# A change to a kernel

A Trainium2 kernel in raw Bass. Each change is traced through the code before it is run; then its result is given, and at the end why.

## The inputs

From the reference program:

~~~python
D_MODEL = 1024
BATCH = 1
SEQ = 256
DEPTH = 2
CHUNK = 64
HEAD_DIM = 64
D_POOL = D_MODEL // 4
POOL_WINDOWS = (2, 4, 8, 16)
N_POOL_GROUPS = len(POOL_WINDOWS)
POOL_GROUP = D_POOL // N_POOL_GROUPS
D_CHUNK = 3 * D_MODEL // 8
N_CHUNK_HEADS = D_CHUNK // HEAD_DIM
LEFT_CHUNKS = 8
BAND = (LEFT_CHUNKS + 1) * CHUNK
REL_CLIP = 128
D_SB = D_MODEL - D_POOL - D_CHUNK
N_SB_HEADS = D_SB // HEAD_DIM
SB_BLOCK = 128
D_IN = D_POOL + 3 * D_CHUNK + 3 * D_SB
D_FF = ((8 * D_MODEL // 3 + 127) // 128) * 128
N_EXPERTS = 8
TOP_K = 2
D_FF_EXPERT = D_FF
N_DENSE = (DEPTH + 1) // 2
N_MOE = DEPTH // 2
ALPHA = (2.0 * DEPTH) ** 0.25
BETA = (8.0 * DEPTH) ** -0.25
LN_EPS = 1e-5
RMS_EPS = 1e-6
NEG_INF = -1e30
DEPTH_2 = 4
N_MIXERS = 3
ROT_DIM = HEAD_DIM // 4
ROPE_THETA = 500000.0
NORM_EPS = 1e-6
D_FF_2 = 4 * D_MODEL
DIFF_HEADS = D_MODEL // (2 * HEAD_DIM)
DIFF_QK_WIDTH = DIFF_HEADS * 2 * HEAD_DIM
DIFF_V_DIM = 2 * HEAD_DIM
DENSE_Q_BLOCK = 128
MOBA_BLOCK = 256
def setup_inputs(seed=0):
    out = dict(first_inputs(seed))
    for name, value in second_inputs(seed + 1).items():
        if name != "x":
            out[name + "_2"] = value
    return out
def setup_inputs(seed=0):
    import zlib
    import numpy as np
    out = dict(_drawn_inputs(seed))
    spreads = {}
    factors = {'pool_scale': 3.129,
     'mlp_norm_g_2': 3.296,
     'diff_lam_q2_2': 4.708,
     'diff_subln_g_2': 3.842,
     'swa_b_in_2': 26.092,
     'swa_sinks_2': 18.114,
     'final_norm_g_2': 7.827}
    for name, (base, spread) in spreads.items():
        noise = np.random.default_rng([zlib.crc32(name.encode()), seed]).standard_normal(out[name].shape)
        drawn = base * np.exp(spread * noise) if base else spread * noise
        out[name] = __import__('jax').numpy.asarray(drawn.astype(out[name].dtype))
    for name, factor in factors.items():
        out[name] = (out[name] * factor).astype(out[name].dtype)
    return out
~~~

## The kernel

This version passes the check below. Parts that the changes do not touch are left out, as marked.

~~~python
import math
from contextlib import ExitStack
import concourse.bass as bass
from concourse import mybir
F32 = mybir.dt.float32
F32R = mybir.dt.float32r
I32 = mybir.dt.int32
U32 = mybir.dt.uint32
ALU = mybir.AluOpType
ACT = mybir.ActivationFunctionType
AX = mybir.AxisListType
P = 128
S, D = 256, 1024
NT = S // P
KT = D // P
HD = 64
D_POOL, D_CHUNK, D_SB = 256, 384, 384
# ... lines 18 to 21 left out
LN_EPS, RMS_EPS, NORM_EPS = 1e-5, 1e-6, 1e-6
# ... lines 23 to 25 left out
HYB, DIFF, MOBA, SWA = range(4)
KIND = [HYB, HYB, DIFF, MOBA, SWA, DIFF]
NL = len(KIND)
NSOFT = {HYB: 6, DIFF: 16, MOBA: 16, SWA: 16}
NSTICK = {HYB: 6, DIFF: 0, MOBA: 0, SWA: 0}
VW = {HYB: 64, DIFF: 128, MOBA: 64, SWA: 64}
OGRP = {HYB: 3, DIFF: 2, MOBA: 4, SWA: 4}
# ... lines 33 to 42 left out
WIDTHS = {HYB: [512] * 5 + [256], DIFF: [512] * 8, MOBA: [512] * 8, SWA: [512] * 8}
NG = len(WIDTHS[HYB])
NR, NH = 6, 4
def before(per_layer):
    return [sum(per_layer[:l]) for l in range(len(per_layer) + 1)]
EV0 = before([2 * len(CHUNKS[k]) for k in KIND])
SOFT0 = before([NSOFT[k] for k in KIND])
STICK0 = before([NSTICK[k] for k in KIND])
HEAD0 = before([NSOFT[k] + NSTICK[k] for k in KIND])
OG0 = before([(NSOFT[k] + NSTICK[k]) // OGRP[k] for k in KIND])
ROPE0 = before([len(ROPES[k]) for k in KIND])
# ... lines 54 to 62 stand in the diff
    def __init__(self):
        self.n = 0
        self.used = [0] * NR
        self.freed = []
        self.proj, self.out, self.gate, self.up, self.down = [], [], [], [], []
        for l in range(NL):
            k = KIND[l]
            self.proj.append([self.take(w // 256, ("proj_done", proj_at(l, c, 1)))
                              for c, (_, w) in enumerate(CHUNKS[k])])
# ... lines 72 to 100 left out
    def take(self, n, last=None):
# ... lines 102 to 112 left out
PLAN = Plan()
NU = PLAN.n
LAST_UNIT = [u for l in range(NL) for u in (PLAN.out[l][-1], PLAN.down[l][max(PLAN.down[l])][-1])]
C_ID, C_TRI, C_ONE, C_FLIP = 0, 128, 256, 384
C_CAUSAL, C_CHUNK, C_WINDOW, C_STRICT, C_STRICTNEG = (512 + 384 * i for i in range(5))
C_IOTA = 512 + 384 * 5
C_INV = C_IOTA + 8
C_HALF = C_INV + 8
# ... lines 121 to 126 stand in the diff
    with ExitStack() as ctx:
        def sb(name, shape, dt=F32, scope=ctx):
            return scope.enter_context(nc.sbuf_tensor(name, shape, dt))
        def sem(name):
            return ctx.enter_context(nc.semaphore(name))
        with ExitStack() as loads:
            raw = [sb(f"raw{s}", [P, 2048], scope=loads) for s in range(NR)]
        wlo = [sb(f"wlo{s}", [P, 2048], F32R) for s in range(NR)]
        whi = [sb(f"whi{s}", [P, 2048], F32R) for s in range(NH)]
        xt_hi = sb("xt_hi", [P, KT, S], F32R)
        xt_lo = sb("xt_lo", [P, KT, S], F32R)
# ... lines 138 to 147 left out
        cos_sin = sb("cos_sin", [P, 2, NT, 8])
        router_w = sb("router_w", [P, KT, N_EXP])
# ... lines 150 to 156 stand in the diff
        nmx = sb("nmx", [P, NT, 16])
        sums = sb("sums", [P, NT, 16])
        esink = sb("esink", [P, NT, 16])
        rinv = sb("rinv", [P, NT, 16])
        sq = sb("sq", [P, NT, 8])
# ... lines 162 to 171 left out
        with ExitStack() as mix:
# ... lines 173 to 188 left out
            with ExitStack() as hyb:
                toep = sb("toep", [P, 6, S], scope=hyb)
                h_mix = sb("h_mix", [P, NT, 2560], scope=hyb)
# ... lines 192 to 214 left out
        bank = [ctx.enter_context(nc.psum_tensor(f"bank{i}", [P, 512], F32)) for i in range(8)]
        ident = cst[:, C_ID:C_ID + P]
# ... lines 217 to 219 left out
        loaded = [sem(f"raw_loaded{s}") for s in range(NR)]
        hi_ready = [sem(f"hi_ready{s}") for s in range(NR)]
        lo_ready = [sem(f"lo_ready{s}") for s in range(NR)]
        used = [sem(f"unit_used{s}") for s in range(NR)]
# ... lines 224 to 241 left out
        nat_ready = sem("natural_ready")
        turned = sem("turned")
        t_hi, t_lo = sem("t_hi"), sem("t_lo")
        proj_done, proj_ev = sem("proj_done"), sem("proj_evacuated")
        acc_done = sem("acc_done")
# ... lines 247 to 252 left out
        pt_done, pt_ready = sem("pt_done"), sem("pt_ready")
        pv_done, o_read = sem("pv_done"), sem("o_read")
# ... lines 255 to 261 stand in the diff
        rope_arg, rope_sin = sem("rope_arg"), sem("rope_sin")
        router_hi_s, router_lo_s = sem("router_hi_ready"), sem("router_lo_ready")
# ... lines 264 to 280 left out
        def wait_used(engine, u):
            name, value = PLAN.freed[u]
            engine.wait_ge({"used": used[u % NR], "proj_done": proj_done, "gate_done": gate_done,
# ... lines 284 to 307 left out
            return bank[(6 if KIND[l] == HYB else 2) + t]
        def nat_cols(h, g, t):
# ... lines 310 to 315 stand in the diff
        def late_parts(l):
            return 4 * LATE[KIND[l]]
# ... lines 318 to 338 left out
        def rotate(engine, link, parts, tmp_at):
            at, todo = 0, []
# ... lines 341 to 358 left out
        def _(sp):
            sp.dma_start(cst[:, 0:P], A["cst"][:, 0:P]).then_inc(ident_loaded, 16)
# ... lines 361 to 378 left out
            next_gain = [0]
            def load_gains(n):
                for _ in range(n):
                    u = next_gain[0]
                    if u >= 3:
                        sp.wait_ge(gain_used, u - 2)
                    sp.dma_start(gain[u % 3][:], gains[u].partition_broadcast(P)).then_inc(gain_loaded[u % 3], 16)
                    next_gain[0] += 1
            def small():
                sp.dma_start(rel_in[:], A["rel_bias"].rearrange("l h n -> (l h) n")).then_inc(got["rel"], 16)
                sp.dma_start(pool_scale[:], A["pool_scale"].partition_broadcast(P)).then_inc(got["pool_scale"], 16)
                sp.dma_start(pos_i[:], A["positions_2"][0].rearrange("(t p) -> p t", p=P),
                             allow_slow_non_contiguous=True).then_inc(got["pos"], 16)
                for i, n in enumerate(("diff_lam_q1_2", "diff_lam_k1_2", "diff_lam_q2_2", "diff_lam_k2_2")):
                    if i:
                        sp.wait_ge(got["lam"], 16 * i)
                    sp.dma_start(lam_in[:, i], A[n].partition_broadcast(P)).then_inc(got["lam"], 16)
                sp.dma_start(subg[:], A["diff_subln_g_2"].partition_broadcast(P)).then_inc(got["subg"], 16)
                sp.dma_start(router_w[:], A["moe_router"][0].rearrange("(k p) e -> p k e", p=P)).then_inc(
                    got["router"], 16)
                sp.dma_start(sinks[:], A["swa_sinks_2"][0].partition_broadcast(P)).then_inc(got["sinks"], 16)
# ... lines 400 to 402 left out
            def load_pool_m():
                sp.dma_start(pool_m[:], A["pool_m"]).then_inc(got["pool_m"], 16)
# ... lines 405 to 420 left out
            def load_experts():
# ... lines 422 to 426 left out
                for g in range(n + 2):
# ... lines 428 to 434 stand in the diff
                        load_gains(3)
                    if g >= 2:
                        load_rows(PLAN.down[1][g - 2], A["moe_wd"][0][(g - 2) // NG], (g - 2) % NG * 512)
            for l in range(NL):
                for c, (col, width) in enumerate(CHUNKS[KIND[l]]):
                    load_cols(PLAN.proj[l][c], w_in[l], col, width)
                    if l == 0 and c == 1:
                        load_pool_m()
                        sp.dma_start(pool_w[:], A["pool_w"].rearrange("l g c d -> c l g d")).then_inc(
                            got["pool_w"], 16)
                    if l == 0 and c == 2:
                        sp.dma_start(cst[:, P:], A["cst"][:, P:]).then_inc(cst_loaded, 16)
                        small()
                    if c == (2 if KIND[l] == SWA else 3):
                        if l == 1:
                            load_pool_m()
# ... lines 451 to 457 stand in the diff
                    sp.wait_ge(rel_done, 2)
                    sp.dma_start(bias_scratch, rel_rev[:]).then_inc(rel_stored, 16)
                    sp.wait_ge(rel_stored, 16)
# ... lines 461 to 466 left out
            for t in range(NT):
                sp.wait_ge(y_done, t + 1)
                sp.dma_start(out[0, t * P:(t + 1) * P, :], y[:, t]).then_inc(stored, 16)
            sp.wait_ge(stored, 16 * NT)
        @block.gpsimd
        def _(pool):
            pool.wait_ge(cst_loaded, 16)
            done = [0]
            def roots(n):
                for _ in range(n):
                    r = done[0]
                    w = ROOTS[r]
                    pool.wait_ge(var_ready, r + 1)
                    pool.tensor_tensor(rstd[:, r % 8, 0:w], var[:, r % 8, 0:w], cst[:, C_HALF:C_HALF + w],
                                       ALU.pow).then_inc(root_ready, 1)
# ... lines 482 to 487 stand in the diff
                        pool.wait_ge(pv_done, SOFT0[l] + NSOFT[KIND[l]] + b - 1)
                    pool.tensor_tensor(zm[:, b % 2], zs[:, b % 2], cst[:, C_STRICTNEG:C_STRICTNEG + 384],
                                       ALU.add).then_inc(zm_ready, 1)
            chain = [0]
            def link(ins):
                chain[0] += 1
                ins.then_inc(pchain, 1)
                pool.wait_ge(pchain, chain[0])
            for l in range(NL):
                if KIND[l] != HYB:
                    roots(2)
                if KIND[l] == SWA:
# ... lines 500 to 503 left out
                roots({HYB: 5, DIFF: 10}.get(KIND[l], 2))
            roots(2)
        @block.tensor
        def _(pe):
            pe.wait_ge(ident_loaded, 16)
            def turn(q, t):
# ... lines 510 to 521 stand in the diff
                pe.wait_ge(got["pool_m"], 16 * (l + 1))
                pe.wait_ge(proj_ev, proj_at(l, 0, 1))
                for gp in range(2):
                    for g in range(2):
                        c = (2 * gp + g) * HD
                        for t in range(NT):
                            mm = pe.matmul(bank[gp][0:HD, g * S:(g + 1) * S], h_mix[:, t, c:c + HD],
# ... lines 529 to 538 left out
            def project_part(l, c, j, t):
# ... lines 540 to 551 left out
                elif t == NT - 1:
                    mm.then_inc(used[u % NR], 1)
            def project(l):
                def tile(c, t, j):
                    if c == 0 and j == 0:
                        pe.wait_ge(t_lo, 12 * l + 2 * t + 2)
# ... lines 558 to 588 left out
            def fold_rows(u, a_hi, a_lo, k, kk, t, begin, end):
                hi, lo = as_rows(whi[u % NH]), as_rows(wlo[u % NR])
                if t == 0:
                    split_ready(u, kk)
                for i, (a, b) in enumerate(((a_hi, hi), (a_lo, hi), (a_hi, lo))):
                    for half in range(2):
                        mm = pe.matmul(bank[4 + 2 * t + half][:, :], a[:, k, t * P:(t + 1) * P],
                                       b[:, kk, half * 512:(half + 1) * 512],
                                       start=begin and i == 0, stop=end and i == 2)
                return mm
            def hidden(g):
                return [h[:, g % 2].rearrange("p (f s) -> p f s", s=S) for h in (h_hi, h_lo)]
            def fold(units, g, first, between=None):
                a_hi, a_lo = hidden(g)
                for j, u in enumerate(units):
                    if j and between is not None:
                        between()
                    for t in range(NT):
                        for kk in range(2):
                            mm = fold_rows(u, a_hi, a_lo, 2 * j + kk, kk, t, first and j == 0 and kk == 0, False)
                    mm.then_inc(used[u % NR], 1)
            def turn_in_last(q, t, n, units, kk, turn_at):
# ... lines 611 to 628 stand in the diff
                for t in range(NT):
                    for n, u in enumerate(units):
# ... lines 631 to 633 left out
                        for kk in range(2):
                            turn_in_last(3 * l + 3, t, n, len(units), kk, int(KIND[l] == HYB))
                            end = n == len(units) - 1 and kk == 1
                            mm = fold_rows(u, *hidden(g), 2 * (n % 2) + kk, kk, t, False, end)
                        if t == 1:
                            mm.then_inc(used[u % NR], 1)
                        elif end:
                            mm.then_inc(acc_done, 1)
            def rise(units, b, done):
                n = len(units)
                k1 = KT // n
                for j, u in enumerate(units):
# ... lines 646 to 655 left out
                    mm.then_inc(used[u % NR] if j < n - 1 else done, 1)
            def step(l, s, units):
                t, all_units = s // 2, step_units(l, s)
                for j in units:
# ... lines 660 to 670 left out
                    elif t == 1:
                        mm.then_inc(used[u % NR], 1)
# ... lines 673 to 740 left out
            def rank():
                before = cst[:, C_STRICT:C_STRICT + P]
# ... lines 743 to 749 left out
            def gather(e, g):
# ... lines 751 to 754 left out
                for k in range(2):
                    at = (2 * (g % 4) + k) * P
# ... lines 757 to 782 left out
            def gate_of(e, wide, i):
# ... lines 784 to 789 left out
                for j, u in enumerate(units):
                    last = j == len(units) - 1
# ... lines 792 to 799 left out
            def up_of(e, wide, i):
# ... lines 801 to 805 left out
                for j, u in enumerate(units):
                    last = j == len(units) - 1
# ... lines 808 to 949 left out
            def soft_heads(l):
                kind = KIND[l]
                n, dv, og, late = NSOFT[kind], VW[kind], OGRP[kind], late_parts(l)
                for i in range(n + 4):
# ... lines 954 to 961 left out
                    if i == 2 and kind == HYB:
                        pe.wait_ge(pool_read, l + 1)
                    if i == 4:
                        pe.wait_ge(proj_ev, EV0[l] + (10 if kind in (DIFF, MOBA) else 2))
# ... lines 966 to 993 left out
                    if 0 <= j < n:
# ... lines 995 to 998 left out
                        for m in range(3):
                            mm = pe.transpose(pt_bank(l, j)[:, m * P:(m + 1) * P],
                                              z[:, s % 4, m * P:(m + 1) * P], ident)
                        mm.then_inc(pt_done, 1)
                    j = i - 4
                    if 0 <= j < n:
# ... lines 1005 to 1010 stand in the diff
                if order % og == 0 and o >= 2:
                    pe.wait_ge(o_read, o - 1)
                b = bank[6 + o % 2]
                at = (order % og) * dv
                half = og * dv
                pe.matmul(b[:, at:at + dv], w[:, 0:P], h[:, 0, vcol:vcol + dv], start=True, stop=True)
                pe.matmul(b[:, half + at:half + at + dv], w[:, P:2 * P], h[:, 0, vcol:vcol + dv],
                          start=True, stop=False)
                pe.matmul(b[:, half + at:half + at + dv], w[:, 2 * P:3 * P], h[:, 1, vcol:vcol + dv],
                          start=False, stop=True).then_inc(pv_done, 1)
            def stick_heads(l):
# ... lines 1022 to 1030 left out
                def sum_up(h):
# ... lines 1032 to 1038 left out
                    pe.matmul(o[:, P:2 * P], ones, sps[:, b % 2, 2 * P:3 * P], start=False, stop=True,
                              skip_group_check=True)
# ... lines 1041 to 1046 stand in the diff
                        for h in (p, p + 1):
                            score(h)
# ... lines 1049 to 1055 left out
            for l in range(NL):
                if l == 0:
                    turn(0, 0)
                    turn(0, 1)
                elif l == 2:
                    turn(6, 0)
                project(l)
                if l == 0:
                    pe.wait_ge(cst_loaded, 16)
# ... lines 1065 to 1072 stand in the diff
                else:
                    dense(l)
        @block.scalar
        def _(act):
            chain = [0]
            def link(ins):
                chain[0] += 1
                ins.then_inc(achain, 1)
                act.wait_ge(achain, chain[0])
            def hi(u, halves=None):
# ... lines 1083 to 1086 left out
                act.wait_ge(loaded[u % NR], u // NR * 16 + 16)
                if halves is None:
                    act.activation(whi[u % NH][:, :], raw[u % NR][:, :], ACT.Copy).then_inc(hi_ready[u % NR], 2)
                else:
                    for half in halves:
                        h = slice(half * 1024, (half + 1) * 1024)
                        act.activation(whi[u % NH][:, h], raw[u % NR][:, h], ACT.Copy).then_inc(hi_ready[u % NR], 1)
# ... lines 1094 to 1096 left out
            def turn(q, t):
                for kq in range(2):
                    n = 2 * t + kq
# ... lines 1100 to 1105 stand in the diff
                    turn(q, 0)
                after(units[-2:])
                if rms:
                    square()
                if q < 3 * NL:
                    turn(q, 1)
            def evacuate(l, c, t):
                if KIND[l] != SWA:
                    col, width = CHUNKS[KIND[l]][c]
                    act.wait_ge(proj_done, proj_at(l, c, t))
                    act.activation(h_of(l)[:, t, col:col + width], proj_bank(l, c, t)[:, 0:width],
                                   ACT.Copy).then_inc(proj_ev, 1)
            def project(l):
# ... lines 1119 to 1121 left out
                for c in range(first_late(l)):
# ... lines 1123 to 1127 left out
                    if KIND[l] == HYB and c == 1:
                        for gp in range(2):
                            act.wait_ge(pool_done, 2 * l + gp + 1)
                            act.activation(pool_t[:, 2 * gp:2 * gp + 2, :],
                                           bank[gp][0:HD, :].rearrange("p (g s) -> p g s", g=2),
                                           ACT.Copy).then_inc(pool_copied, 1)
            def copy_qk(l, j):
# ... lines 1135 to 1138 left out
                act.activation(qk[:, g % 4], turn_bank(l, j)[0:HD, :], ACT.Copy).then_inc(qk_ready, 1)
            def soft_heads(l):
                kind = KIND[l]
                n = NSOFT[kind]
# ... lines 1143 to 1148 stand in the diff
                        act.wait_ge(nmx_ready, s + 1)
                        ins = act.activation(z[:, s % 4, 0:P], z[:, s % 4, 0:P], ACT.Exp, bias=nmx[:, 0, j:j + 1],
# ... lines 1151 to 1153 left out
                        if kind == SWA:
# ... lines 1155 to 1157 left out
                    if 0 <= j < n and kind == DIFF:
                        s = SOFT0[l] + j
                        act.wait_ge(pt_done, s + 1)
                        act.activation(pt[:, s % 4], pt_bank(l, j)[:, 0:384], ACT.Copy).then_inc(pt_ready, 1)
# ... lines 1162 to 1167 left out
            def stick_heads(l):
# ... lines 1169 to 1175 left out
                for p in range(0, n, 2):
# ... lines 1177 to 1191 left out
                    for h in (p, p + 1):
                        b = STICK0[l] + h
                        if h == p:
# ... lines 1195 to 1200 stand in the diff
                act.wait_ge(nat_turned, NAT0[l] + 2 * g + t + 1)
                act.activation(nat_cols(h_hi, g, t), nat_bank(l, t)[:, :].rearrange("p (f s) -> p f s", s=P),
                               ACT.Copy).then_inc(nat_hi, 1)
# ... lines 1204 to 1338 left out
            def setup():
                act.wait_ge(got["router"], 16)
                act.activation(router_hl[:, :, 0, :], router_w[:], ACT.Copy).then_inc(router_hi_s, 1)
# ... lines 1342 to 1346 left out
            def square():
                squares[0] += 1
                act.wait_ge(x_summed, squares[0])
                act.activation(y[:, 1], x[:, 1], ACT.Square, accum_out=sq[:, 1, 0:1]).then_inc(squared, 1)
            for l in range(NL):
                if l == 0:
                    for t in range(NT):
                        turn(0, t)
                    for u in range(NH):
                        hi(u, (0, 1))
                project(l)
# ... lines 1358 to 1365 stand in the diff
                        ins = act.activation(xn_hi[:, t], x[:, t], ACT.Copy)
                    ins.then_inc(xn_hi_ready, 1)
# ... lines 1368 to 1370 left out
                    turn(6, 0)
                    hi(PLAN.proj[2][0][0] - 1 + NH)
                    square()
                    turn(6, 1)
# ... lines 1375 to 1378 left out
        def _(dve):
# ... lines 1380 to 1382 left out
            def link(ins):
                chain[0] += 1
                ins.then_inc(dchain, 1)
                dve.wait_ge(dchain, chain[0])
            def lo(u, halves=None):
                if u >= NU:
                    return
                if halves is None:
                    dve.wait_ge(hi_ready[u % NR], u // NR * 2 + 2)
                    dve.tensor_tensor(wlo[u % NR][:, :], raw[u % NR][:, :], whi[u % NH][:, :].bitcast(F32),
                                      ALU.subtract).then_inc(lo_ready[u % NR], 2)
                else:
                    for half in halves:
                        h = slice(half * 1024, (half + 1) * 1024)
                        dve.wait_ge(hi_ready[u % NR], u // NR * 2 + half + 1)
                        dve.tensor_tensor(wlo[u % NR][:, h], raw[u % NR][:, h], whi[u % NH][:, h].bitcast(F32),
                                          ALU.subtract).then_inc(lo_ready[u % NR], 1)
# ... lines 1400 to 1402 left out
            def turn(q, t):
                for kq in range(2):
                    n = 2 * t + kq
                    dve.wait_ge(t_hi, 4 * q + n + 1)
                    dve.tensor_tensor(xt_lo[:, 4 * kq:4 * kq + 4, t * P:(t + 1) * P],
# ... lines 1408 to 1413 stand in the diff
                dve.tensor_scalar(var[:, r % 8, 0:w], src, scale, eps, ALU.mult, ALU.add).then_inc(var_ready, 1)
                return r
            def root(r):
                dve.wait_ge(root_ready, r + 1)
                return rstd[:, r % 8]
            def next_gain():
                u = gains_at[0]
                gains_at[0] += 1
                dve.wait_ge(gain_loaded[u % 3], 16 * (u // 3 + 1))
                return gain[u % 3]
            def acc_ready(acc, t):
                if t == 0:
                    dve.wait_ge(acc_done, acc + 1 - (acc > 3))
                else:
                    wait_used(dve, LAST_UNIT[acc])
            nat = [0]
            def gain_done(n):
                for _ in range(n):
                    dve.engine_nop().then_inc(gain_used, 1)
            def all_natural(n):
                nat[0] += 2
                dve.wait_ge(nat_ready, nat[0])
# ... lines 1436 to 1456 left out
            def add(acc, t):
# ... lines 1458 to 1472 left out
            def norms(units, acc, q, rms):
# ... lines 1474 to 1490 left out
                else:
                    asked_root = layer_norm_sums(acc, 1)
# ... lines 1493 to 1498 left out
            def norms_of_experts():
# ... lines 1500 to 1502 left out
                asked_root = layer_norm_sums(3, 1)
# ... lines 1504 to 1576 left out
            def finish_group(l, order, soft):
                kind = KIND[l]
# ... lines 1579 to 1587 left out
                if not soft:
                    at = D_POOL + D_CHUNK + (j0 - NSOFT[HYB]) * HD
                    link(dve.tensor_copy(y[:, :, at:at + og * HD].rearrange("p t (h c) -> p t h c", c=HD), src))
                else:
# ... lines 1592 to 1612 left out
                    else:
                        at = (D_POOL if kind == HYB else 0) + j0 * HD
                        link(dve.tensor_tensor(y[:, :, at:at + og * dv].rearrange("p t (h c) -> p t h c", c=dv), src, r,
                                               ALU.mult))
                dve.engine_nop().then_inc(o_read, 1)
            def soft_heads(l):
                kind = KIND[l]
# ... lines 1620 to 1623 left out
                for i in range(n + 4):
                    j = i - 1
                    if 0 <= j < n:
# ... lines 1627 to 1635 left out
                        if kind == SWA:
                            dve.tensor_scalar(nmx[:, :, j], mx[:, :, j], sinks[:, j:j + 1], -1.0, ALU.max,
                                              ALU.mult).then_inc(nmx_ready, 1)
                        else:
                            dve.tensor_scalar(nmx[:, :, j], mx[:, :, j], -1.0, None, ALU.mult).then_inc(nmx_ready, 1)
                    for u, half in late_used(l, i):
                        lo(u + NH, (half,))
                    j = i - 3
                    if 0 <= j < n and kind != DIFF:
# ... lines 1645 to 1650 stand in the diff
                    if i < late_parts(l):
                        c, j, t = late_part(l, i)
                        if j == 1:
                            add_bias(l, c, t)
            def stick_heads(l):
                n = NSTICK[HYB]
                def take_scores(h):
# ... lines 1658 to 1663 left out
                    dve.tensor_scalar(zs[:, b % 2], bank[g % 2][:, 0:384], SCALE, None, ALU.mult).then_inc(z_read, 1)
                def softplus(p):
                    for h in (p, p + 1):
# ... lines 1667 to 1670 left out
                        ins = dve.scalar_tensor_tensor(out=sps[:, b % 2], in0=zs[:, b % 2], scalar=0.0,
                                                       in1=es[:, b % 2], op0=ALU.max, op1=ALU.add)
                    link(ins)
                    for h in (p, p + 1):
                        b = STICK0[l] + h
                        dve.tensor_tensor(sps[:, b % 2], sps[:, b % 2], cst[:, C_STRICT:C_STRICT + 384],
# ... lines 1677 to 1687 stand in the diff
                        dve.wait_ge(zm_ready, b + 1)
                        dve.tensor_tensor(zm[:, b % 2], zm[:, b % 2], bank[4 + b % 2][:, 0:384],
                                          ALU.subtract).then_inc(arg_ready, 1)
# ... lines 1691 to 1732 stand in the diff
                link(dve.tensor_copy(gw[:], parts[:, :, 1]))
                link(dve.tensor_tensor(lg[:], parts[:, :, 0], gw[:], ALU.add))
# ... lines 1735 to 1741 left out
                dve.tensor_tensor(topf[:, :, 3:4], top[:, :, 1:2], top[:, :, 0:1], ALU.subtract).then_inc(gap, 1)
# ... lines 1743 to 1755 left out
                dve.tensor_tensor(chosen[:], chosen[:], top[:], ALU.add).then_inc(gates, 1)
                dve.wait_ge(xn_hi_ready, 1)
                dve.tensor_tensor(xn_lo[:], x[:], xn_hi[:].bitcast(F32), ALU.subtract).then_inc(xn_lo_ready, 1)
# ... lines 1759 to 1858 left out
            def dense(l):
# ... lines 1860 to 1885 left out
                for g in range(NAT[k], n):
# ... lines 1887 to 1904 left out
                    dve.tensor_tensor(h_lo[:, g % 2, 0:w], h_f[:, 0:w], h_hi[:, g % 2, 0:w].bitcast(F32),
                                      ALU.subtract).then_inc(hl_ready, 1)
# ... lines 1907 to 1910 left out
            for l in range(NL):
# ... lines 1912 to 1919 left out
                if KIND[l] == HYB:
                    dve.wait_ge(got["pool_scale"], 16)
                    dve.wait_ge(pool_out, l + 1)
                    dve.tensor_tensor(y[:, :, 0:D_POOL], bank[1][:, :].rearrange("p (t c) -> p t c", t=NT),
                                      pool_scale[:, l].rearrange("p c -> p () c").broadcast_to([P, NT, D_POOL]),
                                      ALU.mult).then_inc(pool_read, 1)
                    dve.wait_ge(pool_read, l + 1)
                    if l == 0:
                        dve.wait_ge(cst_loaded, 16)
# ... lines 1929 to 1941 stand in the diff
                norms(PLAN.out[l], 2 * l, 3 * l + 2, KIND[l] != HYB)
                if l == 1:
# ... lines 1944 to 1998 left out
~~~

## The check

Each version is built for the chip and then run in the instruction-level simulator with its race detector on. The run must end, and the outputs must be finite and agree with the reference within bounds. A version can fail by a data race, a semaphore race, a deadlock, NaN or inf, wrong values, a read of memory that it has not written, or a refusal by the build. The simulator fills memory that was never written with NaN and refuses most reads of bytes that still belong to an earlier tile.

## Change 1, to the kernel above

~~~diff
--- before.py
+++ after.py
@@ -54,9 +54,10 @@
 NAT = {HYB: 1, DIFF: 2, MOBA: 2, SWA: 2}
 GRP0 = before([0 if l == 1 else len(WIDTHS[KIND[l]]) - NAT[KIND[l]] for l in range(NL)])
 STEP0 = before([0 if l == 1 else 4 for l in range(NL)])
+NORMED0 = before([{HYB: 6, DIFF: 8}.get(k, 0) for k in KIND])
 NAT0 = before([0 if l == 1 else 2 * NAT[KIND[l]] for l in range(NL)])
 ROOTS = [w for l in range(NL) for w in (
-    [6, 1, 1, 1, 1] if KIND[l] == HYB else [1, 1] + [2] * (8 * (KIND[l] == DIFF)) + [1, 1])] + [1, 1]
+    [4, 2, 1, 1, 1, 1] if KIND[l] == HYB else [1, 1] + [2] * (8 * (KIND[l] == DIFF)) + [1, 1])] + [1, 1]
 def proj_at(l, c, t):
     return EV0[l] + (2 * t + c if l and c < 2 else 2 * c + t) + 1
 class Plan:
@@ -121,6 +122,7 @@
 C_ONECOL = C_HALF + 16
 C_N = C_ONECOL + 1
 NEG = -1e30
+PARTS = ((0, D_POOL), (D_POOL, D_CHUNK), (D_POOL + D_CHUNK, D_SB))
 TWO_PI_1, TWO_PI_2 = 6.28125, 2 * math.pi - 6.28125
 PI_SAFE = 3.1415925
 def build(nc, A, out, bias_scratch):
@@ -150,7 +152,7 @@
         router_hl = sb("router_hl", [P, KT, 2, N_EXP], F32R)
         stats = sb("stats", [P, NT, 2, 6])
         mv = sb("mv", [P, NT, 2])
-        mv6 = sb("mv6", [P, NT, 3])
+        part_sq = sb("part_sq", [P, NT, 2])
         var = sb("var", [P, 8, 16])
         rstd = sb("rstd", [P, 8, 16])
         mx = sb("mx", [P, NT, 16])
@@ -255,7 +257,7 @@
         sp_log, sp_ready, zm_ready = sem("stick_log"), sem("stick_sp"), sem("stick_zm")
         c_done, arg_ready, w_ready = sem("stick_sums"), sem("stick_arg"), sem("stick_w")
         pool_done, pool_copied, pool_out = sem("pool_done"), sem("pool_copied"), sem("pool_out")
-        pool_read = sem("pool_read")
+        pool_read, normed = sem("pool_read"), sem("parts_normed")
         act_done, h_mid, h_ready = sem("act_done"), sem("h_mid"), sem("h_ready")
         hh_ready, hl_ready = sem("hh_ready"), sem("hl_ready")
         lam_dot, lam_exp = sem("lam_dot"), sem("lam_exp")
@@ -310,6 +312,12 @@
             return h[:, g].rearrange("p (f s) -> p f s", s=S)[:, :, t * P:(t + 1) * P]
         def source(q):
             return x if KIND[q // 3] == HYB and q % 3 != 1 else y
+        def mixed_bank(s):
+            return (bank[2 + s][:, :].rearrange("p (k s) -> p k s", k=4) if s < 2 else
+                    bank[s - 2][:, :].rearrange("p (t k s) -> p t k s", t=NT, k=2))
+        def mixed_cols(x_t, s):
+            return (x_t[:, 0:4, s * P:(s + 1) * P] if s < 2 else
+                    x_t[:, 2 * s:2 * s + 2, :].rearrange("p k (t s) -> p t k s", t=NT))
         def last_units(l):
             n = len(WIDTHS[KIND[l]])
             return PLAN.down[l][n - 2] + PLAN.down[l][n - 1]
@@ -428,7 +436,7 @@
                     if g < n:
                         gate(g)
                         if g == 0:
-                            sp.wait_ge(nat_ready, 8)
+                            sp.wait_ge(normed, NORMED0[2])
                             sp.dma_start(iota[:], A["iota"]).then_inc(got["iota"], 16)
                         up(g)
                     if g == 1:
@@ -451,7 +459,7 @@
                             load_toeplitz(1)
                         load_gains(3 if KIND[l] == HYB else 1)
                         if l == 2:
-                            sp.wait_ge(nat_ready, 8)
+                            sp.wait_ge(normed, NORMED0[2])
                             sp.dma_start(swa_bias, A["swa_b_in_2"][0].partition_broadcast(P)).then_inc(
                                 got["swa_bias"], 16)
                 if l == 0:
@@ -482,6 +490,8 @@
                     done[0] += 1
             def stick_masks(l):
                 for h in range(NSTICK[KIND[l]]):
+                    if h == 2:
+                        roots(1)
                     b = STICK0[l] + h
                     pool.wait_ge(z_read, HEAD0[l] + NSOFT[KIND[l]] + h + 1)
                     if b >= 2:
@@ -510,12 +520,21 @@
                 if q == 0:
                     pe.wait_ge(x_loaded[t], 16)
                 else:
-                    pe.wait_ge(nat_ready, 2 * (q - 1) + t + 1)
+                    pe.wait_ge(nat_ready, 2 * (2 * (q // 3) - (q % 3 == 0)) + t + 1)
                 for kq in range(2):
                     for k in range(4):
                         mm = pe.transpose(bank[2 * t + kq][:, k * P:(k + 1) * P],
                                           source(q)[:, t, (4 * kq + k) * P:(4 * kq + k + 1) * P], ident)
                     mm.then_inc(turned, 1)
+            def turn_mixed(l, s):
+                if KIND[l] in (MOBA, SWA):
+                    pe.wait_ge(o_read, OG0[l] + (2, 2, 3, 4)[s])
+                else:
+                    pe.wait_ge(normed, NORMED0[l] + ((4, 4, 6, 6) if KIND[l] == HYB else (4, 4, 6, 8))[s])
+                for i in range(4):
+                    t, k = (s, i) if s < 2 else (i // 2, 2 * s + i % 2)
+                    mm = pe.transpose(bank[(2, 3, 0, 1)[s]][:, i * P:(i + 1) * P], y[:, t, k * P:(k + 1) * P], ident)
+                mm.then_inc(turned, 1)
             def split_ready(u, half):
                 pe.wait_ge(lo_ready[u % NR], u // NR * 2 + half + 1)
             def pool_means(l):
@@ -611,18 +630,33 @@
                 if t == 1 and n == units - 1 and kk == turn_at and q < 3 * NL:
                     turn(q, 0)
             def out_project(l):
-                units = PLAN.out[l]
-                for t in range(NT):
-                    pe.wait_ge(t_lo, 4 * (3 * l + 1) + 2 * t + 2)
-                    for n, u in enumerate(units):
-                        for kk in range(2):
-                            turn_in_last(3 * l + 2, t, n, len(units), kk, 0)
-                            end = n == len(units) - 1 and kk == 1
-                            mm = fold_rows(u, xt_hi, xt_lo, 2 * n + kk, kk, t, n == 0 and kk == 0, end)
-                        if t == 1:
-                            mm.then_inc(used[u % NR], 1)
-                        elif end:
-                            mm.then_inc(acc_done, 1)
+                units, q = PLAN.out[l], 3 * l + 1
+                def rows(n, t):
+                    u, end = units[n], n == len(units) - 1
+                    if end and t == 1:
+                        turn(3 * l + 2, 0)
+                    for kk in range(2):
+                        mm = fold_rows(u, xt_hi, xt_lo, 2 * n + kk, kk, t, n == 0 and kk == 0, end and kk == 1)
+                    if t == 1:
+                        mm.then_inc(used[u % NR], 1)
+                    elif end:
+                        mm.then_inc(acc_done, 1)
+                pe.wait_ge(t_lo, 4 * q + 2)
+                rows(0, 0)
+                if KIND[l] == HYB:
+                    rows(1, 0)
+                    turn_mixed(l, 2)
+                    turn_mixed(l, 3)
+                    rows(0, 1)
+                else:
+                    turn_mixed(l, 2)
+                    rows(1, 0)
+                    turn_mixed(l, 3)
+                pe.wait_ge(t_lo, 4 * q + 4)
+                rows(2, 0)
+                rows(3, 0)
+                for n in range(int(KIND[l] == HYB), 4):
+                    rows(n, 1)
             def fold_last(l):
                 hb, ng = GRP0[l] - NAT[KIND[l]], len(WIDTHS[KIND[l]])
                 units = last_units(l)
@@ -1005,6 +1039,9 @@
                         s = SOFT0[l] + j
                         pe.wait_ge(pt_ready, s + 1)
                         values(l, j, pt[:, s % 4], dv, og, j, head_cols(l, j)[2])
+                    if i == n and kind != HYB:
+                        for s in range(2):
+                            turn_mixed(l, s)
             def values(l, j, w, dv, og, order, vcol):
                 h = h_of(l)
                 o = OG0[l] + order // og
@@ -1041,6 +1078,9 @@
                     pe.matmul(o[:, 2 * P:3 * P], tri, sps[:, b % 2, 2 * P:3 * P], start=True,
                               stop=True).then_inc(c_done, 1)
                 for p in range(0, n + 2, 2):
+                    if p == n:
+                        for s in range(2):
+                            turn_mixed(l, s)
                     if p < n:
                         for h in (p, p + 1):
                             turn_heads(l, NSOFT[HYB] + h, *stick_cols(h)[0:2])
@@ -1065,8 +1105,6 @@
                 soft_heads(l)
                 if KIND[l] == HYB:
                     stick_heads(l)
-                for t in range(NT):
-                    turn(3 * l + 1, t)
                 out_project(l)
                 if l == 1:
                     moe()
@@ -1100,6 +1138,9 @@
                     act.wait_ge(turned, 4 * q + n + 1)
                     act.activation(xt_hi[:, 4 * kq:4 * kq + 4, t * P:(t + 1) * P],
                                    bank[n][:, :].rearrange("p (k s) -> p k s", k=4), ACT.Copy).then_inc(t_hi, 1)
+            def turn_mixed(l, s):
+                act.wait_ge(turned, 4 * (3 * l + 1) + s + 1)
+                act.activation(mixed_cols(xt_hi, s), mixed_bank(s), ACT.Copy).then_inc(t_hi, 1)
             def norms(units, q, rms):
                 after(units[:-2])
                 if q < 3 * NL:
@@ -1143,6 +1184,9 @@
                 for i in range(max(n + (3 if kind == DIFF else 2), late_parts(l) + 2)):
                     if i < n:
                         copy_qk(l, i)
+                    if i == n + 1 and kind != HYB:
+                        for s in range(2):
+                            turn_mixed(l, s)
                     j = i - 2
                     if 0 <= j < n:
                         s = SOFT0[l] + j
@@ -1195,6 +1239,8 @@
                             act.wait_ge(achain, chain[0])
                         act.activation(es[:, b % 2], es[:, b % 2], ACT.Ln, bias=cst[:, C_ONECOL:C_ONECOL + 1]).then_inc(
                             sp_log, 1)
+                for s in range(2):
+                    turn_mixed(l, s)
                 for h in (n - 2, n - 1):
                     weights(h)
             def take_nat(l, g, t):
@@ -1358,8 +1404,8 @@
                 soft_heads(l)
                 if KIND[l] == HYB:
                     stick_heads(l)
-                for t in range(NT):
-                    turn(3 * l + 1, t)
+                for s in (2, 3):
+                    turn_mixed(l, s)
                 norms(PLAN.out[l], 3 * l + 2, KIND[l] != HYB)
                 if l == 1:
                     for t in range(NT):
@@ -1408,6 +1454,10 @@
                                       bank[n][:, :].rearrange("p (k s) -> p k s", k=4),
                                       xt_hi[:, 4 * kq:4 * kq + 4, t * P:(t + 1) * P].bitcast(F32),
                                       ALU.subtract).then_inc(t_lo, 1)
+            def turn_mixed(l, s):
+                dve.wait_ge(t_hi, 4 * (3 * l + 1) + s + 1)
+                dve.tensor_tensor(mixed_cols(xt_lo, s), mixed_bank(s), mixed_cols(xt_hi, s).bitcast(F32),
+                                  ALU.subtract).then_inc(t_lo, 1)
             def ask_root(src, scale, eps, w):
                 r = asked[0]
                 asked[0] += 1
@@ -1645,6 +1695,9 @@
                         s = SOFT0[l] + j
                         dve.wait_ge(pt_done, s + 1)
                         dve.tensor_copy(pt[:, s % 4], pt_bank(l, j)[:, 0:384]).then_inc(pt_ready, 1)
+                    if i == n + 1 and kind != HYB:
+                        for s in range(2):
+                            turn_mixed(l, s)
                     j = i - 4
                     if 0 <= j < n:
                         finish_group(l, j, True)
@@ -1677,11 +1730,15 @@
                                           ALU.mult).then_inc(sp_ready, 1)
                 for h in range(2):
                     take_scores(h)
+                g, ask_early = next_gain(), early_sums(l)
                 for p in range(0, n, 2):
                     softplus(p)
                     if p + 2 < n:
                         for h in (p + 2, p + 3):
                             take_scores(h)
+                    else:
+                        for s in range(2):
+                            turn_mixed(l, s)
                     for h in (p, p + 1):
                         b = STICK0[l] + h
                         dve.wait_ge(c_done, b + 1)
@@ -1691,42 +1748,45 @@
                     if p:
                         for h in (p - 2, p - 1):
                             finish_group(l, NSOFT[HYB] + h, False)
+                    else:
+                        early_norms(g, ask_early)
                 for h in (n - 2, n - 1):
                     finish_group(l, NSOFT[HYB] + h, False)
-            def mixer_norm(l):
-                g = next_gain()
-                parts = ((0, D_POOL), (D_POOL, D_CHUNK), (D_POOL + D_CHUNK, D_SB))
+                stick_norm(l, g)
+            def early_sums(l):
                 for t in range(NT):
-                    for i, (at, w) in enumerate(parts):
+                    for i, (at, w) in enumerate(PARTS[0:2]):
                         ins = dve.tensor_tensor_reduce(h_mix[:, t, at:at + w], y[:, t, at:at + w], y[:, t, at:at + w],
-                                                       1.0 / w, 0.0, ALU.mult, ALU.add, sq[:, t, i:i + 1])
+                                                       1.0 / w, 0.0, ALU.mult, ALU.add, part_sq[:, t, i:i + 1])
                 link(ins)
-                link(dve.tensor_copy(mv6[:], sq[:, :, 0:3]))
-                r = root(ask_root(mv6[:].rearrange("p t c -> p (t c)"), 1.0, RMS_EPS, 6))
+                return ask_root(part_sq[:].rearrange("p t c -> p (t c)"), 1.0, RMS_EPS, 4)
+            def scale_part(g, t, at, w, r):
+                dve.scalar_tensor_tensor(out=y[:, t, at:at + w], in0=y[:, t, at:at + w], scalar=r, in1=g[:, at:at + w],
+                                         op0=ALU.mult, op1=ALU.mult).then_inc(normed, 1)
+            def early_norms(g, asked_root):
+                r = root(asked_root)
                 for t in range(NT):
-                    for i, (at, w) in enumerate(parts):
-                        ins = dve.scalar_tensor_tensor(out=y[:, t, at:at + w], in0=y[:, t, at:at + w],
-                                                       scalar=r[:, 3 * t + i:3 * t + i + 1], in1=g[:, at:at + w],
-                                                       op0=ALU.mult, op1=ALU.mult)
-                    ins.then_inc(nat_ready, 1)
-                nat[0] += 2
-                dve.wait_ge(nat_ready, nat[0])
+                    for i, (at, w) in enumerate(PARTS[0:2]):
+                        scale_part(g, t, at, w, r[:, 2 * t + i:2 * t + i + 1])
+            def stick_norm(l, g):
+                at, w = PARTS[2]
+                for t in range(NT):
+                    ins = dve.tensor_tensor_reduce(h_mix[:, t, at:at + w], y[:, t, at:at + w], y[:, t, at:at + w],
+                                                   1.0 / w, 0.0, ALU.mult, ALU.add, sq[:, t, 2:3])
+                link(ins)
+                r = root(ask_root(sq[:, :, 2], 1.0, RMS_EPS, 2))
+                for t in range(NT):
+                    scale_part(g, t, at, w, r[:, t:t + 1])
+                dve.wait_ge(normed, NORMED0[l + 1])
                 gain_done(1)
-            def norm_head(l, h, last=False):
+            def norm_head(l, h):
                 r = root(head_asks.pop(0))
                 for t in range(NT):
                     v = y[:, t, h * P:(h + 1) * P]
                     ins = dve.scalar_tensor_tensor(out=v, in0=v, scalar=r[:, t:t + 1], in1=subg[:, DIFF_SLOT[l]],
                                                    op0=ALU.mult, op1=ALU.mult)
-                    if last:
-                        ins.then_inc(nat_ready, 1)
-                if last:
-                    nat[0] += 2
+                ins.then_inc(normed, 1)
             head_asks = []
-            def y_in_place():
-                for _ in range(NT):
-                    dve.engine_nop().then_inc(nat_ready, 1)
-                nat[0] += 2
             def gates_of(l):
                 dve.wait_ge(logits, 1)
                 parts = bank[4][:, 0:32].rearrange("p (t h e) -> p t h e", t=NT, h=2)
@@ -1929,13 +1989,10 @@
                 soft_heads(l)
                 if KIND[l] == HYB:
                     stick_heads(l)
-                    mixer_norm(l)
-                elif KIND[l] == DIFF:
-                    norm_head(l, 7, last=True)
-                else:
-                    y_in_place()
-                for t in range(NT):
-                    turn(3 * l + 1, t)
+                turn_mixed(l, 2)
+                if KIND[l] == DIFF:
+                    norm_head(l, 7)
+                turn_mixed(l, 3)
                 if l == 0:
                     for t in range(NT):
                         dve.wait_ge(x_loaded[t], 16)
~~~

### Trace

1. The diff, hunk by hunk.
- `NORMED0` added; the HYB `ROOTS` go from `[6,1,1,1,1]` to `[4,2,1,1,1,1]`.
- `PARTS` added; `mv6` (24 B) becomes `part_sq` (16 B); semaphore `normed` added.
- `mixed_bank` and `mixed_cols` cover banks 2, 3, 0, 1 and parts of `xt_hi`/`xt_lo`.
- Two SP waits move from `nat_ready` 8 to `normed` `NORMED0[2]`.
- Pool gets `roots(1)` at stick head 2.
- PE: a new `nat_ready` formula, `turn_mixed`, a reordered `out_project`, and calls at `i == n` and `p == n`.
- ACT: `turn_mixed` at `i == n + 1`, after the stick loop, and for s = 2, 3.
- DVE: `turn_mixed`, `early_sums`, `early_norms` and `stick_norm`; `norm_head` increments `normed`; `mixer_norm` and `y_in_place` are removed.

2. Shapes. For s=0, 1 the PE writes (t=s, k=0..3), and `mixed_cols` is `x_t[:, 0:4, s*P:(s+1)*P]`. For s=2, i=0..3 gives (t,k) = (0,4),(0,5),(1,4),(1,5). The bank view `(t k s)` and columns `2*s:2*s+2` = 4, 5 agree. s=3 gives k 6, 7. The new operands for s=2, 3 have three free dimensions. `finish_group` already gives `tensor_tensor` an output `p t h c` of that rank. The ACT output steps only along free dimensions, and its PSUM side is a plain fp32 read. The shapes agree.

3. Does the `normed` arithmetic hold? `NORMED0` = [0,6,12,20,20,20,28]. HYB increments 4 in `early_norms` (2 t × 2 parts) and 2 in `stick_norm`. DIFF increments once per head, 8 in all. In HYB, s=0, 1 need columns 0:512, inside 0:640, so 4 suffices; k 4..7 cross 640, so 6. In DIFF, column tile k is head k, so 4, 4, 6, 8 match. The head's increment sits on t=1, and the Trainium skill's PSUM page describes the VectorE queue as strict FIFO, with updates firing on completion. In MOBA/SWA a group is 4·64 = 256 columns, so 2, 2, 3, 4 groups match; `o_read` follows a linked `y` write.

4. `nat_ready` now rises by 2 per residual norm, two norms a layer. q=2 waits 1, 2. q=3 waits 2·(2−1)+t+1 = 3, 4. q=5 waits 5, 6. q=6 waits 7, 8. The last is q=17: 2·10+t+1 = 21, 22, the first norm of layer 5. `nat[0]` lost the same additions. The old SP value 8 was layer 1's mixer norm, the fourth event; `normed` 12 is the same point. These counts close.

5. Roots. DVE asks w=4 in `early_sums`, w=2 in `stick_norm`, then four of width 1. Pool serves one in `stick_masks` and five after it, six in all. Can Pool and DVE wait on each other? DVE runs `take_scores(0)`, `take_scores(1)`, then asks. Pool masks heads 0 and 1 (z_read present; in layer 1 the `pv_done` values are 17 and 18, and all soft heads give 18), then takes the root. Head 2's score is read at DVE p=0 before `early_norms`. No cycle. `r[:, 2*t+i]` matches `part_sq` `(t c)`, and `link(ins)` stands before the read. `sq[:, :, 2]` is two wide and also linked.

6. Does `early_sums` destroy live data? Its junk goes to `h_mix[:, t, 0:640]` while the stick heads still read `h_mix`. By `D_IN`, the stick columns start at 256+3·384 = 1408 if the projection keeps that order (`stick_cols` is left out). Columns 0:640 are pool and chunk inputs, whose PE reads precede the `pv_done` that DVE waited on in its soft groups. `stick_norm` writes 640:1024, also chunk input. The `y` it reads, 0:640, comes from the pool product (guarded by `pool_read`) and linked soft groups; stick groups write from 640 up. The gain is held until `gain_done(1)`. Closed.

7. Stick order. PE at p=6 waits `normed` 4, produced at DVE p=0, then transposes into banks 2, 3. ACT does its Ln for heads 4, 5, then `turn_mixed`, then `weights(4)`, `weights(5)`. DVE at p=4 does `softplus(4)`, whose logarithms precede the ACT turn, then its own turn, then the subtracts. PE reaches p=6 after work that depends on earlier weights, and ACT leaves only the last two for after the turn. No loop of waits shows.

8. Suspicion: HYB `rows(0, 0)` writes banks 4, 5 after only `t_lo` 4q+2, while DVE subtracts `bank[4 + b % 2]` for heads 4, 5 after those increments. Out-projection comes after `stick_heads` on PE, whose `values` for heads 4, 5 need weights that ACT forms from `arg_ready`, the increment on those subtracts. The printed `w_ready` semaphore carries this, though its wait is in left-out lines. `rows(0, 1)` writes banks 6, 7 only after `turn_mixed(l, 3)` waited `normed` 6, so `finish_group` has read them. Banks 0, 1 are also past their last `take_scores` by then.

9. Non-HYB soft loop, n=16. PE at i=16 has issued values through j=12. MOBA's s=0, 1 need soft heads 0..7, finished at DVE i=11. DIFF needs diff heads 0..3, long behind. At DVE i=17, `pt_done` for j=14 needs PE i=17, past its turn; `t_hi` needs ACT i=17, which needs only PE i=16. It advances.

10. Banks there. At the end of PE i=16 the score of the last head would already have waited for its `qk` copy, freeing a turn bank. `turn_bank` and `pt_bank` are left out, so whether pt transposes use 2, 3 cannot be read; no printed line places them there. `rows(0, 0)` on 4, 5 comes after `values` of j=15, which waited `pt_ready`. t=1 rows on 6, 7 wait `t_lo` 4q+4, after DVE left `soft_heads`.

11. Overwriting `xt_hi`/`xt_lo` early: late projection matmuls are issued before i=16 provided `late_parts` ≤ 16 (`LATE` is left out). `turned` sits on a later PE instruction, and the Trainium skill's TensorE page says matmuls complete in program order. In HYB the stick loop comes later still. Within `out_project`, k 0..3 of both t arrive by 4q+2 and k 4..7 by 4q+4. So HYB `rows(1, 0)` and `rows(0, 1)` read finished columns. The final `turn(3l+2, 0)` follows every t=0 row, and its `nat_ready` wait lies after DVE's reads of banks 0, 1.

12. Accumulation: unit 0 with kk=0 starts each t and unit 3 with kk=1 stops it; no unit is skipped (HYB `range(1,4)` after the early `rows(0, 1)`). `split_ready` runs at t=0, before that unit's t=1. `used` increments once per unit, in unit order. `acc_done` comes once, at `rows(3, 0)`.

13. Weighing: no printed line gives a fault. The riskiest access is the HYB write of banks 4, 5 by `rows(0, 0)` under the last stick subtracts, closed by the `arg_ready` increment on those subtracts, through the weights that `values` needs. The remaining risk is the bank maps and late-part counts in left-out lines. The forecast is that the version passes.

Verdict before the run: it passes the check (chance of passing: 80 in 100).

### Result

The version passed the check. It also gave the right result on a Trainium2 chip.

## Why change 1 passed

A near version deadlocked:

~~~text
DeadlockException: Deadlock detected!
simulate(): machine quiescent with 52 timeline(s) still parked — deadlock:
  core 0 I-1193: parked on SemWait { wait: SyncWait { sync_type: semaphore, id: 182, ant_name: Some("var_ready"), wait_mode: sem_ge_imm, wait_value: Some(11), wait_reg: None }, receive_overhead_ns: 35 }
  core 0 I-211: parked on SemWait { wait: SyncWait { sync_type: semaphore, id: 175, ant_name: Some("natural_ready"), wait_mode: sem_ge_imm, wait_value: Some(8), wait_reg: None }, receive_overhead_ns: 0 }
[cut]
~~~

From that version to this one:

~~~diff
--- before.py
+++ after.py
@@ -437,5 +437,5 @@
                         gate(g)
                         if g == 0:
-                            sp.wait_ge(nat_ready, 8)
+                            sp.wait_ge(normed, NORMED0[2])
                             sp.dma_start(iota[:], A["iota"]).then_inc(got["iota"], 16)
                         up(g)
@@ -460,5 +460,5 @@
                         load_gains(3 if KIND[l] == HYB else 1)
                         if l == 2:
-                            sp.wait_ge(nat_ready, 8)
+                            sp.wait_ge(normed, NORMED0[2])
                             sp.dma_start(swa_bias, A["swa_b_in_2"][0].partition_broadcast(P)).then_inc(
                                 got["swa_bias"], 16)
~~~

The change removes the increments of `nat_ready` by `mixer_norm`, `norm_head` and `y_in_place`, so the counter's meaning shifts for SP as well as for the PE. Before, layer 0 gave 2, 4 and 6, and layer 1's mixer norm gave 8. That event comes before the experts, so SP could wait for it and then load `iota`. Now only the two residual norms of a layer raise it: 2 and 4 in layer 0, 6 and 8 in layer 1. Eight is reached only by the norm after the MoE.

In `load_experts` SP waits at `g == 0`, before `up(g)`. With 8 there, the MoE lacks the up weights and cannot reach the norm that would give 8. The near version shows this: I-211 is parked on `natural_ready` 8. I-1193 waits for `var_ready` 11, the Pool wait for root 10. With six roots a HYB layer, that is the first root of layer 1's norm after the MoE.

`sp.wait_ge(normed, NORMED0[2])` prevents it: 12 is four plus two in each of two HYB layers, the end of layer 1's `stick_norm`, the same event as the old 8. The rule, from code and message: a wait must name an event that does not depend on what its own queue issues later. The `swa_bias` wait alone: not run.

The trace in hindsight. Step 4 decided it: it recounted `nat_ready`, found the old 8 to be layer 1's mixer norm, "the fourth event", and matched it with `normed` 12. It did not go on to say that 8 would now fall after the MoE. Step 6's column order, step 9's head index for the PE transposes, step 10's `turn_bank` and `pt_bank`, step 8's wait on `w_ready` and step 11's `late_parts` rested on left-out lines. The passing run shows no fault there in the simulator, and the chip gave the right result, though neither run shows which unseen line closes each doubt.

To carry over. When a change removes some increments of a shared counter, recount every wait on it, those on the DMA queue included, and check that the event each now names does not need loads queued behind that wait.
